# A change to a kernel

A Trainium2 kernel in raw Bass. Each change is traced through the code before it is run; then its result is given, and at the end why.

## The inputs

From the reference program:

~~~python
D_MODEL = 1024
BATCH = 1
SEQ = 256
DEPTH = 1
CHUNK = 64
D_MIX = D_MODEL
N_GROUPS = 4
GROUP_W = D_MIX // N_GROUPS
HEAD_DIM = 64
FOX_HEADS = GROUP_W // HEAD_DIM
FOX_DH = HEAD_DIM
Q_BLOCK = 128
FOX_BIAS_INIT = 2.0
GDN_HEADS = GROUP_W // HEAD_DIM
GDN_DK = HEAD_DIM
GDN_DV = HEAD_DIM
GDN_CONV = 4
HG_HEADS = GROUP_W // HEAD_DIM
HG_DK = HEAD_DIM
HG_DV = HEAD_DIM
HG_KW = HG_HEADS * HG_DK
GLA_HEADS = GROUP_W // HEAD_DIM
GLA_DV = HEAD_DIM
GLA_DK = HEAD_DIM // 2
GLA_KW = GLA_HEADS * GLA_DK
GLA_RANK = 16
GLA_NORM = 16.0
LA_BLOCK = 16
D_FF = ((8 * D_MODEL // 3 + 255) // 256) * 256
FFN_CONV = 3
EPS = 1e-6
IN_SIZES = (
    3 * GROUP_W, FOX_HEADS,
    3 * GROUP_W, GDN_HEADS, GDN_HEADS, GROUP_W,
    HG_KW, HG_KW, GROUP_W, GROUP_W,
    2 * GLA_KW, GROUP_W, GLA_RANK, GROUP_W,
)
IN_COLS = sum(IN_SIZES)
A_HEADS = 8
A_HEAD_DIM = 64
A_WIDTH = A_HEADS * A_HEAD_DIM
MOBA_BLOCK = 256
MOBA_TOPK = 3
MOBA_Q_CHUNK = 32
B_HEADS = 8
B_NOPE = 64
B_ROPE = 32
def setup_inputs(seed=0):
    out = dict(first_inputs(seed))
    for name, value in second_inputs(seed + 1).items():
        if name != "x":
            out[name + "_2"] = value
    return out
def setup_inputs(seed=0):
    import zlib
    import numpy as np
    out = dict(_drawn_inputs(seed))
    spreads = {}
    factors = {'fox_b_f': 19.006,
     'gla_b_gk': 4.737,
     'ffn_conv_b': 4.253,
     'mix_norm_g_2': 8.0,
     'q_norm_g_2': 8.0,
     'kv_norm_g_2': 8.0,
     'ffn_norm_g_2': 43.766,
     'final_norm_g_2': 7.497}
    for name, (base, spread) in spreads.items():
        noise = np.random.default_rng([zlib.crc32(name.encode()), seed]).standard_normal(out[name].shape)
        drawn = base * np.exp(spread * noise) if base else spread * noise
        out[name] = jnp.asarray(drawn.astype(out[name].dtype))
    for name, factor in factors.items():
        out[name] = (out[name] * factor).astype(out[name].dtype)
    return out
~~~

## The kernel

This version passes the check below. Parts that the changes do not touch are left out, as marked.

~~~python
import itertools
import math
import numpy as np
import concourse.bass as bass
from concourse import mybir
F32 = mybir.dt.float32
F16 = mybir.dt.float16
I32 = mybir.dt.int32
U32 = mybir.dt.uint32
ALU = mybir.AluOpType
ACT = mybir.ActivationFunctionType
AX = mybir.AxisListType
S = 256
D = 1024
EPS = 1e-6
BIG = 1e30
TWO_PI = 2.0 * math.pi
PI_A = 6.28125
PI_B = 0.00193500518798828125
PI_C = TWO_PI - PI_A - PI_B
# ... lines 21 to 29 stand in the diff
X_UP = 16.0
G_UP = 1024.0
FIRST_COLS = [
    ("gdn_b", 4), ("gdn_a", 4), ("fox_f", 4), ("gla_gk", 16), ("hg_f", 256),
    ("hg_q", 256), ("gla_q", 128), ("gla_k", 128),
    ("hg_i", 256), ("gla_v", 256),
    ("fox_q", 256), ("fox_k", 256),
    ("fox_v", 256), ("gdn_z", 256),
    ("hg_g", 256), ("gla_g", 256),
]
FIRST_AT = {}
_o = 0
for _n, _w in FIRST_COLS:
    FIRST_AT[_n] = _o
    _o += _w
NP1 = _o
FIRST_GROUPS = [284, 512, 512, 512, 512, 512]
SECOND_GROUPS = [512] * 7 + [416]
NP2 = 4000
CONST_AT = {}
def constant_block():
    p = np.arange(128)[:, None]
    f = np.arange(128)[None, :]
    parts = []
    def put(name, a):
        CONST_AT[name] = (sum(x.shape[1] for x in parts), a.shape[1])
        parts.append(np.ascontiguousarray(a, dtype=np.float32))
    put("ident", (p == f) * 1.0)
    put("tri", (p <= f) * 1.0)
    put("ones", np.ones((128, 128)))
    put("iota", np.tile(np.arange(128.0), (128, 1)))
    put("half", np.full((128, 16), -0.5))
    freq_a = np.float32(10000.0) ** (-np.arange(0, 64, 2, dtype=np.float32) / np.float32(64))
    freq_b = np.float32(10000.0) ** (-np.arange(0, 32, 2, dtype=np.float32) / np.float32(32))
    put("freq", np.tile(np.concatenate([freq_a, freq_b])[None, :], (128, 1)))
    causal = np.where(f <= p, 0.0, -BIG)
    put("causal", np.concatenate([causal, np.zeros((128, 128)), causal], 1))
    put("striu", (p > f) * 1.0)
    put("tri64", (p <= f) * (p // 64 == f // 64) * 1.0)
    put("bd64", (p // 64 == f // 64) * 1.0)
    put("gmask", np.where((p <= f) & (p // 64 == f // 64), 0.0, -BIG))
    put("hm64", (p // 64 == np.arange(2)[None, :]) * 1.0)
    put("hm32", (p // 32 == np.arange(4)[None, :]) * 1.0)
    for lev in range(7):
        b = 2 << lev
        h = b // 2
        same = p // b == f // b
        put(f"pair{lev}", same * (p % b < h) * (f % b >= h) * 1.0)
    for lev in range(7):
        b = 2 << lev
        h = b // 2
        same = p // b == f // b
        right = (f % b >= h) & (p % b >= h) & (p <= f)
        left = (f % b < h) & (p % b < h) & (p > f)
        put(f"span{lev}", same * (right | left) * 1.0)
    return np.concatenate(parts, 1)
CONSTS = constant_block()
NCONST = CONSTS.shape[1]
COLS = [("norm1", 8), ("norm2", 8), ("mix", 8), ("ffn", 8), ("qn", 2), ("kvn", 1), ("foxq", 1), ("foxk", 1),
        ("gconv", 24), ("fconv", 132), ("fbias", 44)]
COL_AT = {}
_o = 0
for _n, _w in COLS:
    COL_AT[_n] = (_o, _w)
    _o += _w
NCOLS = _o
ROWS = [("foxo", 64), ("gdno", 64), ("hgo", 64), ("glao", 64), ("alog", 4), ("dtb", 4), ("foxb", 4), ("glab", 128)]
ROW_AT = {}
_o = 0
for _n, _w in ROWS:
    ROW_AT[_n] = (_o, _w)
    _o += _w
NROWS = _o
class Sems(dict):
    def __init__(self, nc):
        super().__init__()
        self.nc = nc
    def __missing__(self, name):
        self[name] = self.nc.alloc_semaphore(name)
        return self[name]
# ... lines 110 to 135 left out
        b, _, n = self.of[use]
        return self.filled[b], n
    def free(self, *use):
        b, n, _ = self.of[use]
        return self.emptied[b], n
    def left(self, *use):
        b, n, _ = self.of[use]
# ... lines 143 to 158 left out
def memory(nc):
# ... lines 160 to 169 left out
    m.small = small = sbuf("small", 1024)
# ... lines 171 to 179 left out
    tempo = Arena(small, 0, 1024)
# ... lines 181 to 204 left out
    m.kn, m.kb, m.kg, m.qn, m.qi, m.ko, m.vb = (a.take(2, 256) for _ in range(7))
    m.kom = [a.take(2, 256) for _ in range(2)]
    m.knT, m.kbT, m.qnT, m.qiT = (a.take(8, 128) for _ in range(4))
    m.AD, m.QK = [None, None], [None, None]
    for i in range(2):
        m.AD[i], m.QK[i] = a.take(4, 128), a.take(4, 128)
    m.U, m.T, m.wT = ([x_[:, 4 * i:4 * i + 4, :] for i in range(2)] for x_ in (m.knT, m.kbT, m.qnT))
    spent = [x_.rearrange("p h n -> p (h n)") for x_ in m.AD]
    m.on_sq = {"gdn": spent[0].rearrange("p (t n) -> p t n", t=2)}
    m.u = [spent[1][:, 256 * i:256 * (i + 1)] for i in range(2)]
    m.gkT, m.wgk = a.take(256), a.take(128)
    m.xg = a.take(2, 128)
    m.la, m.q, m.qT, m.kT = {}, {}, {}, {}
    m.la["gla"], m.q["gla"], m.qT["gla"], m.kT["gla"] = a.take(2, 128), a.take(2, 128), a.take(1, 256), a.take(1, 256)
    m.la["hg"] = a.take(2, 256)
    opened = a.at
    m.kin, m.q["hg"] = a.take(2, 256), a.take(2, 256)
    m.qT["hg"], m.kT["hg"] = a.take(2, 256), a.take(2, 256)
    squared = a.at
    m.fox_sq = a.take(2, 512)
    m.qT["fox"], m.kT["fox"] = a.take(8, 128), a.take(8, 128)
    m.crow = a.take(4, 256)
    m.kTm, m.AT, m.E, m.Q, m.Kl, m.XT, m.o = {}, {}, {}, {}, {}, {}, {}
    m.gate = {"gla": P1(m, "gla_g"), "hg": P1(m, "hg_g")}
    lent = Arena(m.ring, 2 * SLOT, 5 * SLOT)
    early = Arena(t, mixers_at - 1536, mixers_at)
    for n, nb, turned in (("gla", 1, squared), ("hg", 2, opened)):
        m.kTm[n] = Arena(t, turned, turned + 1024).take(4, 256)
        m.AT[n] = [lent.take(4, 128) for _ in range(2)]
        m.E[n] = [early.take(nb, 256) for _ in range(2)]
        m.Q[n] = [a.take(nb, 256) for _ in range(2)]
        at = lent.at
        m.Kl[n] = [lent.take(4, 256) for _ in range(2)]
        last = Arena(m.ring, at, lent.at)
        m.XT[n] = last.take(4, 128)
        last.take(512)
        m.o[n], m.on_sq[n] = last.take(2, 256), last.take(2, 256)
    m.o["gdn"] = m.qn
    m.o["fox"] = a.take(2, 256)
    m.sc, m.pt = {}, {}
    m.on_sq["fox"] = t[:, a.at:a.at + 512].rearrange("p (t n) -> p t n", t=2)
    m.sc["fox"], m.pt["fox"] = [a.take(384) for _ in range(3)], [a.take(384) for _ in range(3)]
    a = Arena(t, 0, 512)
    rot = m.rot = a.take(2, 2, 48)
    m.cos, m.sin = rot[:, 0], rot[:, 1]
    m.ang, m.kk, m.posf = a.take(2, 48), a.take(2, 48), a.take(2)
    a = Arena(t, 512, END)
    m.ah, m.al = (a.take(22 * 128).bitcast(F16).rearrange("p (c n) -> p c n", c=22) for _ in range(2))
    m.us = [a.take(2, 256) for _ in range(4)]
    m.MT = a.take(8, 256)
    assert a.at == 10240
    m.hh, m.hl = (halves(12288 + 1024 * i).rearrange("p (c n) -> p c n", c=8) for i in range(2))
    m.bufs = [split_buffers(14336)]
    a = Arena(t, 512, END)
    m.P2 = a.take(2, NP2)
    m.rtmp = [a.take(512) for _ in range(4)]
    m.YA, m.YB = a.take(2, 512), a.take(2, 512)
    m.qT["moba"], m.kT["moba"] = a.take(16, 128), a.take(16, 128)
    m.sc["moba"], m.pt["moba"] = [a.take(384) for _ in range(3)], [a.take(384) for _ in range(3)]
    m.lat_sq = [a.take(2, 256), a.take(2, 128)]
    m.qT["mla"], m.kT["mla"] = a.take(16, 128), a.take(16, 128)
    m.cT = a.take(3, 256)
    m.QN, m.KV, m.KF = a.take(2, 768), a.take(2, 1024), a.take(2, 768)
    m.sc["mla"], m.pt["mla"] = [a.take(384) for _ in range(3)], [a.take(384) for _ in range(3)]
    m.o["moba"], m.o["mla"] = m.YA, m.YB
    m.gates = m.P2[:, :, 1952:4000]
    def f16(ap, *shape):
        ap = ap.bitcast(F16)
        if len(shape) == 2:
            return ap.rearrange("p (a b) -> p a b", a=shape[0])
        if len(shape) == 3:
            return ap.rearrange("p (a b c) -> p a b c", a=shape[0], b=shape[1])
        if len(shape) == 4:
            return ap.rearrange("p (a b c d) -> p a b c d", a=shape[0], b=shape[1], c=shape[2])
        return ap
    spare = m.ring[:, 4 * SLOT:5 * SLOT]
    lent = m.ring[:, 3 * SLOT:4 * SLOT]
    m.answers = t[:, 0:32768].rearrange("p (j n) -> p j n", n=256)
    at0, _ = CONST_AT["causal"]
    a = Arena(m.cst, at0, NCONST)
# ... lines 285 to 291 stand in the diff
    ht = m.HT.rearrange("p c n -> p (c n)")
    m.halves_h, m.halves_l = ([f16(b_[:, 1024 * i:1024 * (i + 1)]) for b_ in (x_, spare, ht)] for i in range(2))
    a = Arena(t, 32768, END)
    m.oh1 = [f16(a.take(512), 4, 128, 2) for _ in range(2)]
    m.oh2 = [f16(lent[:, 1024 * k:1024 * (k + 1)], 2, 4, 128, 2) for k in range(2)]
    m.bufs.append(split_buffers(11264))
    a = Arena(t, 19968, 32768)
    m.qq = a.take(16, 256)
    m.sl = [a.take(16, 128) for _ in range(2)]
    m.s2 = [a.take(128) for _ in range(2)]
    m.top = [a.take(16, 16) for _ in range(2)]
    m.idx = [a.take(16, 16) for _ in range(2)]
    m.idf = [a.take(16, 16) for _ in range(2)]
    m.best = [a.take(8, 16) for _ in range(2)]
    m.pos = [a.take(8, 16) for _ in range(2)]
    m.cand = m.qq[:, 0:8, :]
    m.c2 = [a.take(256) for _ in range(2)]
    m.pa, m.pf = a.take(2, 128), a.take(2, 128)
    m.selidx = [a.take(2, 128) for _ in range(2)]
    m.slot_gate = [a.take(8, 16) for _ in range(2)]
    m.gsum = a.take(8)
    m.eq = [m.qq[:, 8:16, :].rearrange("p a (b n) -> p (a b) n", n=16),
            m.sl[0].rearrange("p a (b n) -> p (a b) n", n=16)]
    m.res, m.junk, m.X_back = whole(0), whole(2 * D), whole(4 * D)
    m.final_gain = t[:, 6 * D:7 * D]
    return m
def K(m, name):
    a, n = CONST_AT[name]
    return m.cst[:, a:a + n]
def C(m, name, i=0, n=1):
    a, _ = COL_AT[name]
    return m.cols[:, a + i:a + i + n]
def R(m, name):
    a, n = ROW_AT[name]
    return m.rows[:, a:a + n]
def P1(m, name):
    at = FIRST_AT[name]
    return m.P1[:, :, at:at + dict(FIRST_COLS)[name]]
def heads(ap, w=64):
    return ap.rearrange("p t (h w) -> p t h w", w=w)
def over(sc, w=64):
    return sc.unsqueeze(3).broadcast_to([128, sc.shape[1], sc.shape[2], w])
def four(ap):
    return ap.rearrange("p (h n) -> p h n", h=4)
class Loads:
    def __init__(self, d, ring, s):
        self.ring, self.s = ring, s
        self.src, self.at = [], {}
        def part(name, flat, sizes):
            self.at[name] = len(self.src)
            at = 0
            for n in sizes:
                self.src.append(flat[at:at + 128 * n].rearrange("(p n) -> p n", p=128))
                at += 128 * n
        part("w_in_t", d["w_in_t"], [2048] * 3)
        part("w_in_n", d["w_in_n"], [4 * w for w in FIRST_GROUPS for _ in range(2)])
        part("w_out", d["w_out_n"], [2048] * 4)
        part("w_up", d["w_up_t"], [2048] * 22)
        part("w_down", d["w_down_n"], [2048] * 11)
        part("w_in2", d["w_in2_n"], [4 * w for w in SECOND_GROUPS for _ in range(2)])
        part("w_a", d["w_a_n"], [2048] * 2)
        part("w_b", d["w_b_n"], [2048] * 2)
        part("w_out2", d["w_out2_n"], [2048] * 4)
        part("w_query", d["w_query_t"], [2048] * 8)
        part("sub", d["sub_t"], [2048])
        self.k = [i % NSLOTS for i in range(len(self.src))]
        self.u, self.v = {}, {}
        for q in range(64):
            self.u[q] = len(self.src)
            self.src.append(d["expert_u"][q])
            self.k.append(q % 3)
        for q in range(64):
            self.v[q] = len(self.src)
            self.src.append(d["expert_v"][q])
            self.k.append((1, 2, 0, 3)[q % 4])
        self.nth = [self.k[:i + 1].count(k) for i, k in enumerate(self.k)]
        self.before = [max((j for j in range(i) if self.k[j] == k), default=None) for i, k in enumerate(self.k)]
    def slot(self, i):
        k = self.k[i]
        return self.ring[:, k * SLOT:k * SLOT + self.src[i].shape[1]]
# ... lines 372 to 375 left out
def by_turns(*gens):
    live = list(gens)
    while live:
        for g in list(live):
            try:
                next(g)
# ... lines 382 to 385 left out
    for _ in by_turns(*gens):
# ... lines 387 to 390 left out
def projection_and_openings(first, mixers):
    for i, _ in enumerate(first):
        yield
        if i in OPENINGS:
            next(mixers[OPENINGS[i]])
            yield
def first_mixers(gdn, first, mixers):
    side = itertools.chain(projection_and_openings(first, mixers), by_turns(*mixers))
    for n, _ in enumerate(gdn):
        for _ in range(2 if n < 18 else 1):
            next(side, None)
    for _ in side:
        pass
def conv_and_first(conv, first):
    for _ in range(3):
        next(conv)
    for _ in range(4):
        next(first)
# ... lines 409 to 411 left out
def tensor_program(k):
    pe, s, m, ps, ld = k.nc.tensor, k.s, k.m, k.ps, k.ld
# ... lines 414 to 430 left out
    def three(out_, stat, mov, start, stop, between=None):
        pe.matmul(out_, stat[0], mov[0], start=start, stop=False)
        if between:
            next(between, None)
        pe.matmul(out_, stat[0], mov[1], start=False, stop=False)
        if between:
            next(between, None)
# ... lines 438 to 458 left out
    def project_split(name, hT, widths, first, order):
        for g, t in order:
# ... lines 461 to 463 left out
            for c in range(8):
# ... lines 465 to 467 left out
                mov = [x_.rearrange("p (c n) -> p c n", n=w)[:, c % 4, :] for x_ in k.split_buffer(j, 4 * w)]
                mm = three(b[:, 0:w], [x_[:, c, ts_] for x_ in hT], mov, c == 0, c == 7)
            mm.then_inc(ps.fill(name, g, t), 1)
            yield
    def products_split(name, n, hT, first, nth):
        for i in range(n):
            j = first + i
            w = [x_.rearrange("p (c n) -> p c n", c=8) for x_ in k.split_buffer(j, 2048)]
            b = ps.take(pe, name, i)
            pe.wait_ge(s["split_lo"], j + 1)
            for at, tokens in ((0, 128), (128, 128)) if i == 0 else ((0, 256),):
# ... lines 479 to 482 left out
                for kk in range(2):
                    for c in range(8):
                        mm = three(b[:, kk * 256 + at:kk * 256 + at + tokens],
                                   [x_[:, c, kk * 128:(kk + 1) * 128] for x_ in w],
                                   [x_[:, c, at:at + tokens] for x_ in hT], c == 0, c == 7)
# ... lines 488 to 796 left out
    for n, _ in enumerate(project("out", m.MT, [512, 512], ld.at["w_out"], order=by_tiles(0, 2))):
# ... lines 798 to 801 left out
    def down(q, tiles):
        w = [x_.rearrange("p (c n) -> p c n", c=2) for x_ in k.split_buffer(SPLIT_OF["w_down"] + q, 2048)]
        for c in range(2):
            kk = 2 * q + c
            for t in tiles:
                for hf in range(2):
                    mm = three(xb[2 * t + hf][:, :], [x_[:, kk, t * 128:(t + 1) * 128] for x_ in (m.ah, m.al)],
                               [x_[:, c, hf * 512:(hf + 1) * 512] for x_ in w], kk == 0, kk == 21)
# ... lines 810 to 825 left out
    for _ in range(2):
        next(proj2)
# ... lines 828 to 896 left out
    for n, _ in enumerate(project("out2", HT, [512, 512], ld.at["w_out2"], order=by_tiles(0, 2))):
# ... lines 898 to 922 left out
    def expert_in(q):
        kk = (q - WHOLE) % 3
        w_h, w_l = (x_[kk].rearrange("p (j c n) -> p j c n", j=2, c=8) for x_ in (m.halves_h, m.halves_l))
        b = ps.take(pe, "u", q)
        between = gates(q - LATE) if 0 <= q - LATE < 32 else iter(())
        pe.wait_ge(s["expert_lo"], q - WHOLE + 1)
# ... lines 929 to 933 left out
        for _ in between:
# ... lines 935 to 942 left out
    def gates(g):
        oh1, oh2 = m.oh1[g % 2], m.oh2[g % 2]
        for hf in range(2):
            b = ps.take(pe, "G", g, hf, evictions=2)
            if hf == 0:
                pe.wait_ge(s["one_hots"], g + 1)
            for i in range(4):
                for part in range(2):
                    mm = pe.matmul(b[:, i * 128:(i + 1) * 128], oh1[:, 2 * hf + i // 2, :, i % 2],
                                   oh2[:, part, 2 * hf + i // 2, :, i % 2],
                                   start=(part == 0), stop=(part == 1))
                    if (i, part) == (3, 1):
                        mm.then_inc(ps.fill("G", g, hf), 1)
                    yield
    for q in range(64):
        if q < WHOLE:
# ... lines 959 to 961 left out
        if q in SLOTS_AFTER:
            slots(SLOTS_AFTER.index(q))
    acc = [ps.take(pe, "acc", i, hold=True, counted=False) for i in range(4)]
    for q in range(64):
        kk = (64 - WHOLE + q) % 3
        pe.wait_ge(s["expert_lo"], 64 - WHOLE + q + 1)
        pe.wait_ge(s["w_lo"], q + 1)
        w_h, w_l = (x_[kk].rearrange("p (j n) -> p j n", j=2) for x_ in (m.halves_h, m.halves_l))
        order = [(j, t) for j in range(2) for t in range(2)]
        for j, t in order if q < 63 else sorted(order, key=lambda o: o[1]):
            for hf in range(2):
                cs = slice(hf * 512, (hf + 1) * 512)
                ts_ = slice(t * 128, (t + 1) * 128)
                mm = three(acc[2 * t + hf][:, :], (m.Wh[q % 2][:, j, ts_], m.Wl[q % 2][:, j, ts_]),
                           (w_h[:, j, cs], w_l[:, j, cs]), q == 0 and j == 0, q == 63 and j == 1)
            if q == 63 and (j, t) == (1, 0):
                mm.then_inc(s["v_done"], 1)
        mm.then_inc(s["v_done"], 1)
def vector_program(k):
    nv, s, m, ps, ld = k.nc.vector, k.s, k.m, k.ps, k.ld
# ... lines 982 to 1021 left out
    def h_lo(n, t):
        hi, lo = (m.xh, m.xl) if n == 3 else (m.hh, m.hl)
        for q in range(2):
            at = (slice(None), slice(4 * q, 4 * q + 4), slice(t * 128, (t + 1) * 128))
            nv.wait_ge(s["h_high"], 4 * (n - 1) + 2 * t + q + 1)
            nv.scalar_tensor_tensor(out=lo[at], in0=m.HT[at], scalar=X_UP, in1=hi[at],
                                    op0=ALU.mult, op1=ALU.subtract).then_inc(s["h_split"], 1)
    def split_lo(j):
# ... lines 1030 to 1033 left out
        nv.scalar_tensor_tensor(out=lo, in0=ld.slot(i), scalar=W_UP, in1=hi,
                                op0=ALU.mult, op1=ALU.subtract).then_inc(s["split_lo"], 1)
# ... lines 1036 to 1063 left out
        nv.scalar_tensor_tensor(out=dst, in0=x, scalar=-1.0, in1=x, op0=ALU.mult,
                                op1=ALU.min).then_inc(s["soft_in"], 1)
    def log_sigmoid(n, dst, x):
        nv.wait_ge(s["soft_ln"], n)
        return nv.scalar_tensor_tensor(out=dst, in0=x, scalar=0.0, in1=dst, op0=ALU.min, op1=ALU.subtract)
# ... lines 1069 to 1149 left out
    def gdn():
# ... lines 1151 to 1165 left out
        nv.scalar_tensor_tensor(out=g, in0=sp, scalar=-1.0, in1=m.ea.unsqueeze(1).broadcast_to([128, 2, 4]),
                                op0=ALU.mult, op1=ALU.mult).then_inc(s["gdn_g"], 1)
# ... lines 1168 to 1178 left out
        nv.tensor_tensor(m.ek.rearrange("p t h -> p (t h)"), m.Gl, m.Gc, ALU.subtract).then_inc(s["gdn_ek"], 1)
# ... lines 1180 to 1194 left out
        for t in range(2):
            nv.wait_ge(*ps.full("gdn_dec", t))
            nv.tensor_tensor(m.Yb[t], four(ps.tile("gdn_dec", t)[:, :]),
                             m.Gc[:, 4 * t:4 * t + 4].unsqueeze(2).broadcast_to([128, 4, 128]),
                             ALU.subtract).then_inc(ps.empty("gdn_dec", t), 1)
# ... lines 1200 to 1217 left out
        for lev in range(1, 6):
            for t in range(2):
                yield
                if lev < 5:
                    use = ("gdn_tr", t, lev)
                    nv.wait_ge(*ps.full(*use))
                    nv.tensor_tensor(m.T[t], m.T[t], four(ps.tile(*use)[:, :]),
                                     ALU.subtract).then_inc(ps.empty(*use), 1)
                use = ("gdn_up", t, lev)
                nv.wait_ge(*ps.full(*use))
                nv.tensor_tensor(m.U[t], m.U[t], four(ps.tile(*use)[:, :]), ALU.subtract).then_inc(ps.empty(*use), 1)
# ... lines 1229 to 1234 left out
        for j in range(4):
            t = j // 2
            now, nxt = St[j % 2], St[(j + 1) % 2]
            if j:
# ... lines 1239 to 1245 left out
                nv.tensor_tensor(vn[j % 2], m.u[t], ps.tile("gdn_v", j)[:, 0:256],
                                 ALU.subtract).then_inc(ps.empty("gdn_v", j), 1)
# ... lines 1248 to 1374 left out
    def add_to_x(name, g, t):
        x_ = m.X[:, t, g * 512:(g + 1) * 512]
        nv.wait_ge(*ps.full(name, g, t))
        nv.tensor_tensor(x_, x_, ps.tile(name, g, t)[:, :], ALU.add).then_inc(ps.empty(name, g, t), 1)
# ... lines 1379 to 1405 left out
        for which, shift in ((0, 0.25), (1, 0.0)):
# ... lines 1407 to 1426 left out
    def act_lo(i):
        nv.wait_ge(s["act_hi"], i + 1)
        nv.scalar_tensor_tensor(out=m.al[:, i, :], in0=m.us[i % 4][:, 0, :], scalar=ACT_UP, in1=m.ah[:, i, :],
                                op0=ALU.mult, op1=ALU.subtract).then_inc(s["act_lo"], 1)
# ... lines 1431 to 1456 left out
    def add_tile(t):
        nv.wait_ge(*((s["down_first"], 1) if t == 0 else (s["down"], 11)))
        for hf in range(2):
            x_ = m.X[:, t, hf * 512:(hf + 1) * 512]
            use = ("down", 2 * t + hf)
            nv.scalar_tensor_tensor(out=x_, in0=ps.tile(*use)[:, :], scalar=1.0 / (W_UP * ACT_UP), in1=x_,
# ... lines 1463 to 1483 left out
    def rope(t, buf, n_heads, stride, at, half, f0):
# ... lines 1485 to 1488 left out
        tmp = [x_[:, 0:n_heads * half].rearrange("p (h w) -> p h w", w=half) for x_ in m.rtmp]
# ... lines 1490 to 1494 left out
        nv.tensor_tensor(x1, tmp[0], tmp[1], ALU.subtract)
# ... lines 1496 to 1598 left out
    def choose(t):
# ... lines 1600 to 1609 left out
        for h in range(0, 8, 2):
# ... lines 1611 to 1613 left out
            if h == 6:
                ins.then_inc(s["chosen"], 1)
            yield
    def name_slots(t):
        gate, best, pos, pa, pf = m.slot_gate[t], m.best[t], m.pos[t], m.pa, m.pf
        nv.wait_ge(s["chosen"], t + 1)
        nv.tensor_tensor(gate, best, best[:, :, 0:1].broadcast_to([128, 8, 16]),
                         ALU.subtract).then_inc(s["gate_in"], 1)
        pz = pos.rearrange("p h k -> p (h k)").bitcast(U32)
        nv.tensor_scalar(pa[:, 0, :].bitcast(U32), pz, 4, None, ALU.logical_shift_right)
        c = step(nv.tensor_scalar(pa[:, 1, :].bitcast(U32), pz, 15, None, ALU.bitwise_and))
        after(c)
        c = step(nv.tensor_copy(pf, pa.bitcast(U32)))
        iv = m.idf[t].rearrange("p (h s) k -> p h s k", s=2)
        yield
        eqh = [x_.rearrange("p (h k) a -> p h k a", h=8) for x_ in m.eq]
        places = K(m, "iota")[:, 0:16].unsqueeze(1).broadcast_to([128, 128, 16])
        if t == 0:
            for i in range(2):
                for q4 in range(4):
                    nv.wait_ge(*ps.free("sub", i, q4))
        for i in range(2):
            choice = pf[:, i, :].unsqueeze(2).broadcast_to([128, 128, 16])
            number = iv[:, :, i, :].unsqueeze(2).broadcast_to([128, 8, 16, 16])
            after(c)
            c = step(nv.tensor_tensor(m.eq[i], places, choice, ALU.is_equal))
            after(c)
            c = step(nv.tensor_tensor(eqh[i], eqh[i], number, ALU.mult))
            after(c)
            c = step(nv.tensor_reduce(m.selidx[t][:, i, :], m.eq[i], AX.X, ALU.add))
            yield
        nv.wait_ge(s["gate_exp"], t + 1)
        c = step(nv.tensor_reduce(m.gsum, gate, AX.X, ALU.add))
        after(c)
        c = step(nv.reciprocal(m.gsum, m.gsum))
        after(c)
        nv.tensor_tensor(gate, gate, m.gsum.unsqueeze(2).broadcast_to([128, 8, 16]),
                         ALU.mult).then_inc(s["slots_named"], 1)
        yield
    def slots_evicted(t):
        b = ps.tile("slots", t)
        sl_ = slice(t * 128, (t + 1) * 128)
        nv.wait_ge(*ps.full("slots", t))
        nv.tensor_copy(m.slots16[:, 0:2, sl_], b[:, 0:256].rearrange("p (k n) -> p k n", k=2))
        c = step(nv.tensor_scalar(m.slots16[:, 2, sl_], b[:, 256:384], G_UP, None, ALU.mult))
        after(c)
        nv.scalar_tensor_tensor(out=m.slots16[:, 3, sl_], in0=b[:, 256:384], scalar=G_UP, in1=m.slots16[:, 2, sl_],
                                op0=ALU.mult, op1=ALU.subtract).then_inc(ps.empty("slots", t), 1)
        yield
    second, naming = choose(1), [name_slots(0), name_slots(1)]
    chosen = all_of(choose(0), naming[0], itertools.islice(second, 2), slots_evicted(0), second, naming[1])
    def expert_lo(n):
        i, kk = k.expert(n), n % 3
        nv.wait_ge(s["expert_hi"], n + 1)
        nv.scalar_tensor_tensor(out=m.halves_l[kk], in0=ld.slot(i), scalar=W_UP, in1=m.halves_h[kk],
                                op0=ALU.mult, op1=ALU.subtract).then_inc(s["expert_lo"], 1)
    def one_hots(g):
        t0, oh1, oh2 = 8 * g, m.oh1[g % 2], m.oh2[g % 2]
        shape = [128, 4, 128, 2]
        numbers = m.iota2.unsqueeze(1).broadcast_to(shape)
        of = [m.slots16[:, i, t0:t0 + 8].rearrange("p (b n) -> p b n", b=4).unsqueeze(2).broadcast_to(shape)
              for i in range(4)]
        nv.wait_ge(*ps.free("slots", g // 16))
        if g >= 2:
            nv.wait_ge(*ps.full("G", g - 2, 1))
        c = step(nv.tensor_tensor(oh2[:, 0], numbers, of[1], ALU.is_equal))
        nv.tensor_tensor(oh1, numbers, of[0], ALU.is_equal)
        after(c)
        c = step(nv.tensor_tensor(oh2[:, 1], oh2[:, 0], of[3], ALU.mult))
        after(c)
        nv.tensor_tensor(oh2[:, 0], oh2[:, 0], of[2], ALU.mult).then_inc(s["one_hots"], 1)
    def weigh(g):
        n = 2 * k.answered(g)
        nv.wait_ge(*ps.free("u", k.answered(g) - 1))
        for hf in range(2):
            e = m.answers[:, 0:n, 8 * g + 4 * hf:8 * g + 4 * hf + 4]
            nv.wait_ge(*ps.left("G", g, hf))
            nv.scalar_tensor_tensor(out=e, in0=ps.tile("G", g, hf)[:, :].rearrange("p (t j) -> p j t", t=4)[:, 0:n, :],
                                    scalar=1.0 / G_UP, in1=e, op0=ALU.mult,
                                    op1=ALU.mult).then_inc(ps.empty("G", g, hf), 1)
    def weigh_late(q):
        n = k.gated(q)
        w = m.answers[:, 2 * q:2 * q + 2, 0:n]
        if n < 256:
            nv.wait_ge(s["late"], q - LATE + 1)
        else:
            nv.wait_ge(*ps.free("u", q))
# ... lines 1701 to 1728 stand in the diff
            w_lo(q + 2)
    ss = m.fin
    nv.wait_ge(s["x_back"], 32)
    for t in range(2):
        nv.wait_ge(s["v_done"], 64 + t)
        for hf in range(2):
            hs_ = slice(hf * 512, (hf + 1) * 512)
            nv.scalar_tensor_tensor(out=m.X_back[:, t, hs_], in0=ps.tile("acc", 2 * t + hf)[:, :], scalar=1.0 / W_UP,
                                    in1=m.X_back[:, t, hs_], op0=ALU.mult, op1=ALU.add).then_inc(s["x_final"], 1)
        s_ = ss[:, 2 * t:2 * t + 1]
        nv.wait_ge(s["final_squared"], t + 1)
        c = step(nv.tensor_tensor(s_, s_, ss[:, 2 * t + 1:2 * t + 2], ALU.add))
        after(c)
        variance(("final", t), s_, 1.0 / D)
        nv.wait_ge(s["rstd"], k.power["final", t])
        if t == 0:
            nv.wait_ge(s["final_gain_landed"], 16)
        nv.scalar_tensor_tensor(out=m.res[:, t, :], in0=m.X_back[:, t, :], scalar=s_, in1=m.final_gain,
                                op0=ALU.mult, op1=ALU.mult).then_inc(s["result"], 1)
def scalar_program(k):
    na, s, m, ps, ld = k.nc.scalar, k.s, k.m, k.ps, k.ld
    steps = [0]
    def step(ins):
        ins.then_inc(s["scalar_step"], 1)
        steps[0] += 1
        return steps[0]
    def after(n):
        na.wait_ge(s["scalar_step"], n)
    def phase(n):
        na.drain().then_inc(s["phase"], 1)
        na.wait_ge(s["phase"], 4 * n)
    def evict(use, dst, src, scale=None):
        na.wait_ge(*ps.full(*use))
        if scale is None:
            na.copy(dst, src).then_inc(ps.empty(*use), 1)
        else:
            na.activation(dst, src, ACT.Copy, scale=scale).then_inc(ps.empty(*use), 1)
    def norm_square(n, t, *added):
        for hf in range(2):
            na.wait_ge(*added[hf % len(added)])
            hs_ = slice(hf * 512, (hf + 1) * 512)
            ins = na.activation(m.xs[n][:, t, hs_], m.X[:, t, hs_], ACT.Square,
                                accum_out=m.ss[n][:, 2 * t + hf:2 * t + hf + 1])
        ins.then_inc(s["norm_squared"], 1)
    def norm_scaled(n, t):
        na.wait_ge(s["rstd"], k.power["norm", n, t])
        na.activation(m.xs[n][:, t, 0:512], m.X[:, t, 0:512], ACT.Copy,
                      scale=m.ss[n][:, 2 * t:2 * t + 1]).then_inc(s["norm_half_a"], 1)
    def norm_turned(n, t):
        b = ps.tile("norm", n, t, 0)
        na.wait_ge(*ps.full("norm", n, t, 0))
        for i in range(4):
            ins = na.activation(m.HT[:, i, t * 128:(t + 1) * 128], b[:, i * 128:(i + 1) * 128], ACT.Copy,
                                scale=C(m, ("norm1", "norm2", "mix", "ffn")[n], i))
        ins.then_inc(ps.empty("norm", n, t, 0), 1)
    def h_hi(n, t):
        hi = m.xh if n == 3 else m.hh
        for q in range(2):
            at = (slice(None), slice(4 * q, 4 * q + 4), slice(t * 128, (t + 1) * 128))
            na.wait_ge(*ps.free("norm", n, t, q))
            na.activation(hi[at], m.HT[at], ACT.Copy, scale=X_UP).then_inc(s["h_high"], 1)
    def split_hi(j, freed=None):
        i = k.split_load(j)
        hi, _ = k.split_buffer(j, ld.src[i].shape[1])
        na.wait_ge(*ld.landed(i))
        if freed:
            na.wait_ge(*freed)
        na.activation(hi, ld.slot(i), ACT.Copy, scale=W_UP).then_inc(s["split_hi"], 1)
    def soft(n, ap):
        na.wait_ge(s["soft_in"], n)
        c = step(na.activation(ap, ap, ACT.Exp))
        after(c)
        na.activation(ap, ap, ACT.Ln, bias=1.0).then_inc(s["soft_ln"], 1)
    def attention(p, n_heads, base):
        sums, mx, sc = m.sums[p], m.mx[p], m.sc[p]
        sem = "moba" if p == "fox" else p
        def scores(h):
            na.wait_ge(s[sem + "_max"], base + h + 1)
            for i, at in enumerate((slice(0, 128), slice(128, 384))):
                ins = na.activation(sc[h % 3][:, at], sc[h % 3][:, at], ACT.Exp, bias=mx[:, 2 * h + i:2 * h + i + 1],
# ... lines 1809 to 2036 left out
            for t in range(2):
                if t == 0:
                    use = ("proj2b", g - 4, t)
                    evict(use, m.P2[:, t, g * 512:g * 512 + w], ps.tile(*use)[:, 0:w])
                yield
    def moba():
        for n, dst in enumerate((m.qT["moba"], m.kT["moba"])):
            for i in (0, 2):
                use = ("moba_T", n, i)
                evict(use, dst[0:64, 4 * i:4 * i + 4, :], four(ps.tile(*use)[0:64, :]))
            yield
        yield from attention("moba", 8, 4)
    def latent():
        yield
        for t in range(2):
            evict(("lat_q", t, 0), m.QN[:, t, 0:384], ps.tile("lat_q", t, 0)[:, 0:384])
        yield
        for t in range(2):
            evict(("lat_kv", t, 0), m.KV[:, t, 0:512], ps.tile("lat_kv", t, 0)[:, :])
        yield
        yield
        na.wait_ge(*ps.full("lat_kv", 1, 1))
        for n, dst in enumerate((m.qT["mla"], m.kT["mla"])):
            for i in (0, 2):
                use = ("mla_T", n, i)
                evict(use, dst[0:96, 4 * i:4 * i + 4, :], four(ps.tile(*use)[0:96, :]))
        yield
        yield from attention("mla", 8, 0)
    run(second(), moba(), latent())
    for g in range(4):
        for t in range(2):
            na.wait_ge(*ps.free("proj2b", g, t))
    na.activation(m.gates, m.gates, ACT.Sigmoid).then_inc(s["gates"], 1)
    phase(2)
    for p, at in (("moba", 0), ("mla", 4)):
        use = (p, "y_T", 0)
        evict(use, m.HT[:, at:at + 4, 0:128], four(ps.tile(*use)[:, :]))
    phase(3)
    whole_T("merged_T", m.HT)
    added_and_normed("out2", 3, 41)
    for i in range(8):
        if i % 2 == 0:
            evict(("query", i), m.qq[:, 2 * i:2 * i + 2, :],
                  ps.tile("query", i)[:, :].rearrange("p (k n) -> p k n", k=2), UN)
        if 45 + i < 49:
            split_hi(45 + i, ps.full("query", i))
    phase(4)
    for t in range(2):
        for q4 in range(4):
            use = ("sub", t, q4)
            evict(use, m.sl[t][:, 4 * q4:4 * q4 + 4, :], four(ps.tile(*use)[:, :]))
    def expert_hi(n):
        i, kk = k.expert(n), n % 3
        na.wait_ge(*ld.landed(i))
        if n == 0:
            na.wait_ge(s["x_kept"], 32)
        elif n == 2:
            na.wait_ge(*ps.full("u", WHOLE - 1))
        elif 3 <= n < 67 - WHOLE:
            na.wait_ge(*ps.full("u", n - 3 + WHOLE))
        elif n >= 67 - WHOLE:
            na.wait_ge(s["v_done"], n - 66 + WHOLE)
        na.activation(m.halves_h[kk], ld.slot(i), ACT.Copy, scale=W_UP).then_inc(s["expert_hi"], 1)
    def gelu(q):
        n = k.gated(q)
        src = ps.tile("u", q)[:, :].rearrange("p (j n) -> p j n", j=2)
        scale = 1.0 if q < WHOLE else UN
        na.wait_ge(*ps.full("u", q))
        if n:
            if q - LATE >= 2:
                na.wait_ge(s["late_weighed"], q - LATE - 1)
            ins = na.activation(m.late[q % 2][:, :, 0:n], src[:, :, 0:n], ACT.Gelu, scale=scale)
            ins.then_inc(s["late"] if n < 256 else ps.empty("u", q), 1)
        if n < 256:
            ins = na.activation(m.answers[:, 2 * q:2 * q + 2, n:256], src[:, :, n:256], ACT.Gelu, scale=scale)
            ins.then_inc(ps.empty("u", q), 1)
    def keep_gates(g):
        n = 2 * k.answered(g)
        for hf in range(2):
            na.wait_ge(*ps.full("G", g, hf))
# ... lines 2117 to 2141 stand in the diff
        if q + 3 < 64:
            expert_hi(64 - WHOLE + q + 3)
    for t in range(2):
        for hf in range(2):
            hs_ = slice(hf * 512, (hf + 1) * 512)
            na.wait_ge(s["x_final"], 2 * t + hf + 1)
            ins = na.activation(m.junk[:, t, hs_], m.X_back[:, t, hs_], ACT.Square,
                                accum_out=m.fin[:, 2 * t + hf:2 * t + hf + 1])
        ins.then_inc(s["final_squared"], 1)
def gpsimd_program(k):
    ng, s, m, ps = k.nc.gpsimd, k.s, k.m, k.ps
    powers = [0]
    def phase(n):
        ng.drain().then_inc(s["phase"], 1)
        ng.wait_ge(s["phase"], 4 * n)
    def power(ap, name=None):
        n = ap.shape[-1]
        powers[0] += 1
        assert name is None or k.power[name] == powers[0], name
        ng.wait_ge(s["variance"], powers[0])
        ng.tensor_tensor(ap, ap, K(m, "half")[:, 0:n], ALU.pow).then_inc(s["rstd"], 1)
    def flat(ap):
        return ap.rearrange("p t h -> p (t h)")
    with k.nc.allow_non_contiguous_dma(reason="positions to partitions"):
        ng.dma_start(m.positions.bitcast(I32),
                     k.d["positions"].rearrange("b (t p) -> p (b t)", p=128)).then_inc(s["positions_landed"], 16)
    ng.wait_ge(s["consts_landed"], 32)
    for t in range(2):
        power(m.ss[0][:, 2 * t:2 * t + 1])
    ng.wait_ge(s["rest_landed"], 32)
    def projection():
        for _ in range(24):
            yield
    def gdn():
        vv, kk_ = m.qkv[:, :, 512:768], m.qkv[:, :, 256:512]
        power(flat(m.gdn_rstd))
        yield
        yield
        ng.wait_ge(s["gdn_scales"], 1)
        ng.tensor_tensor(heads(m.kg), heads(kk_), over(m.s_kg), ALU.mult)
        ng.tensor_tensor(heads(m.ko), heads(kk_), over(m.s_ko), ALU.mult)
        ng.tensor_tensor(heads(m.vb), heads(vv), over(m.beta), ALU.mult).then_inc(s["gdn_pool_scaled"], 1)
        ng.wait_ge(s["gdn_pool_scaled"], 1)
        for j in range(2):
            ng.tensor_scalar(m.kom[j], m.ko, K(m, "bd64")[:, 64 * j:64 * j + 1], None,
                             ALU.mult).then_inc(s["gdn_pool_scaled"], 1)
        for _ in range(6):
            yield
        def pairs(t, lev):
            ng.tensor_tensor(m.offs[t][lev % 2], m.AD[t], K(m, f"pair{lev}").unsqueeze(1).broadcast_to([128, 4, 128]),
                             ALU.mult).then_inc(s[f"gdn_off{t}"], 1)
        for t in range(2):
            ng.wait_ge(*ps.free("gdn_AD", t, 1))
            pairs(t, 0)
            pairs(t, 1)
        for t in range(2):
            ng.wait_ge(s["gdn_U"], t + 1)
            pairs(t, 2)
        yield
        for lev in range(1, 6):
            for t in range(2):
                if lev <= 3:
                    ng.wait_ge(*ps.full("gdn_y", t, lev))
                    pairs(t, lev + 2)
                yield
                yield
        yield
        for _ in range(8):
            yield
        power(flat(m.on_rstd["gdn"]), ("out", "gdn"))
        yield
    def decayed(p, nb):
        hpb = 4 // nb
        def level_inputs(lev):
            kk = lev % 2
            ng.wait_ge(*ps.free(p, "span", lev))
            for h in (0, 2):
                ins = ng.tensor_tensor(m.Kl[p][kk][:, h, :], m.kTm[p][:, h, :], m.E[p][kk][:, h // hpb, :], ALU.mult)
            ins.then_inc(s[p + "_lev_pool"], 1)
        for i in range(2 * nb):
# ... lines 2222 to 2238 left out
        for _ in range(3):
# ... lines 2240 to 2243 left out
        for _ in range(3):
# ... lines 2245 to 2248 left out
        for _ in range(4):
            yield
        for _ in range(6):
# ... lines 2252 to 2255 left out
    for _ in range(4):
        next(first)
# ... lines 2258 to 2270 left out
        for _ in range(8):
            yield
    def moba():
        for _ in range(12):
# ... lines 2275 to 2282 left out
        for _ in range(3):
# ... lines 2284 to 2300 left out
    def choose(t):
# ... lines 2302 to 2306 left out
        else:
            ng.wait_ge(s["chosen"], 1)
# ... lines 2309 to 2318 left out
def sync_program(k):
    sp, s, m, ps, ld = k.nc.sync, k.s, k.m, k.ps, k.ld
# ... lines 2321 to 2331 left out
    read += [ps.full("u", q) if q < WHOLE else (s["expert_lo"], q - WHOLE + 1) for q in range(64)]
    read += [(s["expert_lo"], 64 - WHOLE + q + 1) for q in range(64)]
    for i, src in enumerate(ld.src):
# ... lines 2335 to 2340 left out
        if i == ld.v[40]:
            sp.wait_ge(s["v_done"], 30)
# ... lines 2343 to 2345 left out
        if i == ld.v[3]:
            sp.wait_ge(*ps.full("G", 31, 1))
# ... lines 2348 to 2358 left out
def program(nc, d, out):
# ... lines 2360 to 2363 left out
    k.ps = Banks(nc, k.s)
# ... lines 2365 to 2371 left out
    def split_buffer(j, n):
        bufs, i = (k.m.bufs[0], j) if j < 41 else (k.m.bufs[1], j - 41)
        return [x_[:, 0:n] for x_ in bufs[i % 4]]
    def expert(n):
        return k.ld.u[n + WHOLE] if n < 64 - WHOLE else k.ld.v[n - 64 + WHOLE]
    def answered(g):
        return LATE + g
    def gated(q):
        return 8 * min(32, max(0, q - LATE + 1))
# ... lines 2381 to 2461 left out
~~~

## The check

Each version is built for the chip and then run in the instruction-level simulator with its race detector on. The run must end, and the outputs must be finite and agree with the reference within bounds. A version can fail by a data race, a semaphore race, a deadlock, NaN or inf, wrong values, a read of memory that it has not written, or a refusal by the build. The simulator fills memory that was never written with NaN and refuses most reads of bytes that still belong to an earlier tile.

## Change 1, to the kernel above

~~~diff
--- before.py
+++ after.py
@@ -21,9 +21,10 @@
 ROUND = 12582912.0
 SLOT = 2048
 NSLOTS = 5
-WHOLE = 8
+WHOLE = 5
 LATE = 31
-SLOTS_AFTER = (12, 29)
+SLOTS_AFTER = (11, 30)
+EXP_AFTER = (8, 27)
 OPENINGS = {4: 0, 5: 0, 6: 0, 8: 1, 9: 1, 10: 1, 13: 2, 14: 2, 15: 2, 16: 2}
 W_UP = 64.0
 ACT_UP = 4.0
@@ -285,7 +286,8 @@
     m.xh, m.xl = (f16(a.take(1024), 8, 256) for _ in range(2))
     late = [a.take(512), small[:, 0:512]]
     m.late = [x_.rearrange("p (j n) -> p j n", j=2) for x_ in late]
-    m.Wh, m.Wl = ([f16(late[i][:, 256 * k:256 * (k + 1)], 2, 256) for k in range(2)] for i in range(2))
+    m.Wh, m.Wl = ([f16(x_[:, 256 * k:256 * (k + 1)], 2, 256) for k in range(2)]
+                  for x_ in (late[0], small[:, 512:1024]))
     m.slots16 = f16(small[:, 512:1024], 4, 256)
     m.iota2 = f16(m.cst[:, 128:256], 128, 2)
     x_ = m.X.rearrange("p t n -> p (t n)")
@@ -1701,28 +1703,30 @@
         for hf in range(2):
             nv.wait_ge(*ps.free("G", n // 8 - 1, hf))
         nv.tensor_tensor(w, w, m.late[q % 2][:, :, 0:n], ALU.mult).then_inc(s["late_weighed"], 1)
+    def w_lo(n):
+        nv.wait_ge(s["w_hi"], n + 1)
+        nv.tensor_tensor(m.Wl[n % 2], m.answers[:, 2 * n:2 * n + 2, :], m.Wh[n % 2], ALU.subtract).then_inc(s["w_lo"], 1)
     nv.tensor_copy(m.iota2, K(m, "iota").unsqueeze(2).broadcast_to([128, 128, 2])).then_inc(s["iota"], 1)
-    for _ in range(12):
+    for _ in range(11):
         next(chosen)
     expert_lo(0)
     expert_lo(1)
     nv.wait_ge(s["iota"], 1)
     for q in range(WHOLE, 64):
         expert_lo(q + 2 - WHOLE)
-        next(chosen, None)
+        if q % 8 != 7:
+            next(chosen, None)
         if q == SLOTS_AFTER[1] + 1:
             next(slots_evicted(1))
         if 0 <= q + 1 - LATE < 32:
             one_hots(q + 1 - LATE)
         if 0 <= q - LATE < 32:
             weigh(q - LATE)
+        if q == 63:
+            w_lo(0)
+            w_lo(1)
         if q >= LATE:
             weigh_late(q)
-    def w_lo(n):
-        nv.wait_ge(s["w_hi"], n + 1)
-        nv.tensor_tensor(m.Wl[n % 2], m.answers[:, 2 * n:2 * n + 2, :], m.Wh[n % 2], ALU.subtract).then_inc(s["w_lo"], 1)
-    w_lo(0)
-    w_lo(1)
     for q in range(64):
         if q + 2 < 64:
             expert_lo(64 - WHOLE + q + 2)
@@ -2117,25 +2121,27 @@
             na.activation(m.answers[:, n:128, 8 * g + 4 * hf:8 * g + 4 * hf + 4],
                           ps.tile("G", g, hf)[:, :].rearrange("p (t j) -> p j t", t=4)[:, n:128, :],
                           ACT.Copy, scale=1.0 / G_UP).then_inc(ps.empty("G", g, hf), 1)
+    def w_hi(n):
+        if n >= 2:
+            na.wait_ge(s["v_done"], n - 1)
+        na.copy(m.Wh[n % 2], m.answers[:, 2 * n:2 * n + 2, :]).then_inc(s["w_hi"], 1)
     for q in range(64):
+        if q == 63:
+            na.wait_ge(s["late_weighed"], 63 - LATE)
+            for hf in range(2):
+                na.wait_ge(*ps.free("G", 31, hf))
+            w_hi(0)
+            w_hi(1)
         gelu(q)
         for t in range(2):
-            if q == SLOTS_AFTER[t] - 3:
+            if q == EXP_AFTER[t]:
                 na.wait_ge(s["gate_in"], t + 1)
                 na.activation(m.slot_gate[t], m.slot_gate[t], ACT.Exp).then_inc(s["gate_exp"], 1)
         if 0 <= q - LATE < 32:
             keep_gates(q - LATE)
         if q >= WHOLE - 3:
             expert_hi(q + 3 - WHOLE)
-    def w_hi(n):
-        if n >= 2:
-            na.wait_ge(s["v_done"], n - 1)
-        na.copy(m.Wh[n % 2], m.answers[:, 2 * n:2 * n + 2, :]).then_inc(s["w_hi"], 1)
     na.wait_ge(s["late_weighed"], 64 - LATE)
-    for hf in range(2):
-        na.wait_ge(*ps.free("G", 31, hf))
-    w_hi(0)
-    w_hi(1)
     for q in range(64):
         if q + 2 < 64:
             w_hi(q + 2)
~~~

### Trace

1. Hunks in order.
 - Constants: `WHOLE` 8→5, `SLOTS_AFTER` (12, 29)→(11, 30), new `EXP_AFTER` (8, 27).
 - Memory: `m.Wh` stays in `late[0]`. `m.Wl` moves from `late[1]` (`small[:, 0:512]`) to `small[:, 512:1024]`, the bytes of `m.slots16`.
 - Vector: `w_lo` is defined earlier, 11 steps of `chosen` run before the loop, the step is skipped when `q % 8 == 7`, and `w_lo(0)`, `w_lo(1)` move to q=63.
 - Scalar: `w_hi(0)`, `w_hi(1)` move before `gelu(63)` with their waits. The gate Exp is placed by `EXP_AFTER`.

2. Do all indices follow `WHOLE`=5? Split experts are n=0..58 for u[5..63] and n=59..122 for v.
 - Scalar `expert_hi(q+3-WHOLE)` starts at q=2 with n=0 and ends at q=63 with n=61. The last loop then issues 62 up to 59+63=122.
 - Vector issues n=0, 1, then q=5→2, q=63→60. The last loop starts at 61 and ends at 122.
 - Tensor reads `kk=(q-5)%3` with `expert_lo` ≥ q-4, then `kk=(59+q)%3` with ≥ 60+q. Neither gap nor repeat appears.

3. Are the `halves_h` buffers free on reuse? The buffer of n was last used by n-3.
 - n=3 waits `full("u", 5)`, the reader of n=0. n=61 waits `full("u", 63)`, the reader of n=58. n=62 waits `v_done` ≥ 1, the reader of n=59. All match.
 - First fills: n=0 lies over X and waits `x_kept` 32. n=2 lies over HT and waits `full("u", 4)`, the last whole expert.
 - n=1 lies in ring slot 4. The loads before the experts number 3+12+4+22+11+16+2+2+4+8=84, so `sub` is load 84, in slot 84%5=4. Scalar has evicted all eight `("sub", t, q4)` products first, so the readers are finished.

4. Can the earlier demand for `x_kept` hang? Scalar wants it at q=2. Whole experts 0..4 need no `expert_lo`, and u[5..7] reuse slots freed by whole experts 2..4. The first expert load that needs `expert_lo` is u[8]. The line issuing the `x_kept` transfers is left out. A cycle needs it placed at u[8] or later, and nothing printed says so.

5. Where do the steps of `chosen` land? `name_slots` has 4 yields and `slots_evicted` has 1. Part of `choose` is left out, so its count C must be inferred. In the old code step s fell at q=s-5 in the loop. C=12 puts `slots_named` for t=0 at step 16 (q=11) and for t=1 at step 33 (q=28), each just before slots at 12 and 29. The fit on both supports C=12.

6. New timetable with C=12.
 - Eleven steps come first, then q=5→12, 6→13, 7 skipped, 8→14, 9→15, 10→16, 11→17, 12→18, 13→19.
 - `gate_in` 1 is at q=6. Scalar Exp follows `gelu(8)`, which needs `expert_lo` ≥ 4, issued at vector q=6. Vector waits `gate_exp` 1 at q=10. No cycle.
 - `slots(0)` follows tensor q=11, which needs `expert_lo(6)` from vector q=9, and names from q=10. Its eviction is at vector q=13.
 - Skips at 15 and 23 give q=26→30 (`gate_in` 2) and q=29→33. Exp after `gelu(27)` needs `expert_lo(22)`, issued at vector q=25. The wait at q=29 is met.
 - `slots(1)` follows tensor q=30 and needs `expert_lo(25)` from vector q=28. Eviction is at vector q=31.

7. Does later `slots(1)` leave enough time for its consumers? `one_hots(0)` at vector q=30 waits only for slots 0. `one_hots(16)` is at q=46, well after q=31. Could tensor q=31 wait for the slots bank while vector waits for tensor? At q=31 vector runs `expert_lo(28)` and then evicts slots 1 before `one_hots(1)` and `weigh(0)`. The eviction depends only on tensor q=30, so it comes free.

8. Do writes to `m.answers` now hit live choosing buffers? These buffers start at column 19968 = 39·512, so gelu q<39 stays below. `keep_gates(0)` writes rows 62..127, columns 15872 and up, for the first tokens, and so reaches into `selidx`, which `slots(1)` is expected to read. It waits `full("G", 0, hf)`. Those products are issued in tensor q=31, after `slots(1)`, and the Trainium skill's tensor engine page says matmuls complete in program order. `name_slots(1)` ended at vector q=29, before `slots(1)`. The skipped steps do not push it past 31.

9. `w_hi(0)` and `w_hi(1)` before `gelu(63)` write `late[0]`. The last reader is `weigh_late(62)`. `late_weighed` rises once per q from 31, so q=62 makes it 32, and the wait is for 63-31=32. `gelu(63)` uses `late[1]`, now separate from both Wh and Wl; this is why Wl had to move.

10. Are `answers` rows 0..3 final then? `weigh(31)` runs at vector q=62 over tokens 248..255, rows 0..123. Scalar waits `free("G", 31, hf)`, both halves, with two evictions counted, so that product is in. Its own `keep_gates(31)` is at scalar q=62, touching rows 124..127 only. `gelu(63)` touches no row below 126. The data equals that of the former place.

11. Could q=63 hang? `w_hi` needs only vector q=62. Vector at 63 first runs `expert_lo(60)`, whose `expert_hi(60)` scalar issued at q=62. Then `w_lo` waits `w_hi` 1 and 2, issued before `gelu(63)`; tensor u63 needs `expert_lo(58)`, from vector q=61. Nothing closes a loop. `weigh_late(63)` with n=256 waits `free("u", 63)`, incremented by the gelu.

12. Wl over `slots16`: `one_hots(31)` at q=61 is the last reader. `w_lo(0)` waits `w_hi`, which waited for G 31, made from those one-hots, so the reads are over. Each Wl is 2·256 fp16 = 1024 bytes, 256 fp32 columns; two fill 512..1023 exactly. Reuse: `w_lo(2)` waits `w_hi` 3, which waits `v_done` 1, after the product that read buffer 0.

13. Does anything else live in `small[:, 512:1024]` at the end? `m.fin` is written while the t=1 products may still read Wl[1]. Its place is left out; a clash would need it inside the former `slots16` bytes. This stays unsettled, with no printed sign of it.

14. V loads: v[0], v[1], v[2] take slots 1, 2, 0 after u[61], u[62], u[63], released by `expert_lo` up to 59, issued at vector q=61. v[3] waits for G 31. The gelu scale switches at `WHOLE` as the tensor branch does.

15. Weighing: every index follows the constant and the timetable keeps its slack. The riskiest new access is `w_hi(0)` into `late[0]` with Wl over `slots16`, closed by `na.wait_ge(s["late_weighed"], 63 - LATE)` and the two `free("G", 31, hf)` waits. What remains is the unseen placement of `m.fin`, the `x_kept` transfers and the inferred C. The forecast is that it passes.

Verdict before the run: it passes the check (chance of passing: 84 in 100).

### Result

The version passed the check. It also gave the right result on a Trainium2 chip.

## Why change 1 passed

A near version failed with a data race:

~~~text
RaceCondition: Single-core race (core 0)
WRITE(arena) without proper synchronization with prior op READ(arena) which is PE instruction #4610, but this WRITE is only synchronized with PE instructions through #4609.
Prior Instruction I-5410 :  PE Matmult wait:S[slots_named]>=2 out=[dt.float32@bank1_set:[[512, 128], [1, 128]]] in=[dt.float32@cst_set:[[3270, 128], [1, 128]], dt.float32@arena_set+31744:[[33920, 128], [1, 128]]] start_tensor_calc=True stop_tensor_calc=True is_transpose=True tile_size=(128, 128) tile_position=(0, 0) 
[cut]
~~~

From that version to this one:

~~~diff
--- before.py
+++ after.py
@@ -24,5 +24,5 @@
 WHOLE = 5
 LATE = 31
-SLOTS_AFTER = (11, 31)
+SLOTS_AFTER = (11, 30)
 EXP_AFTER = (8, 27)
 OPENINGS = {4: 0, 5: 0, 6: 0, 8: 1, 9: 1, 10: 1, 13: 2, 14: 2, 15: 2, 16: 2}
~~~

The tightest place is the reuse of the choosing buffers as `m.answers`. By the takes in `memory`, from column 19968, `m.selidx[1]` occupies columns 31744 to 31999. `keep_gates(0)` on Scalar writes rows 62 to 127 of `m.answers`, columns 15872 and up, for the first tokens, so it lands there. Its guard is `na.wait_ge(*ps.full("G", g, hf))`, behind `gelu(31)` with `full("u", 31)`. Both cover PE work only through `expert_in(31)`, where the `G` products of g=0 are issued.

`SLOTS_AFTER = (11, 30)` puts `slots(1)` before that work. PE matmuls complete in program order (skill page), so the same waits cover its reads.

With 31, `slots(1)` follows `expert_in(31)`. The message fits: PE #4610, waiting `slots_named` >= 2, is a transpose reading 128 columns at arena 31744, while the write is synchronized only through #4609. The writer is not named; `keep_gates(0)` is likely. The rule that a write on another engine needs synchronization covering the earlier read comes from the message.

The trace in hindsight. The forecast was right. Step 8 decided it: it named `keep_gates(0)` over `selidx` and the order of `slots(1)` before the `G` products, which is what the near version breaks. The last step instead ranked `w_hi(0)` as the riskiest access; that one also holds, by 63-31=32 `late_weighed` increments. Step 3 has one wrong phrase: the sum 84 counts the loads before `sub`, so 85 loads stand before the experts; its index 84 and slot 84%5=4 for `sub` are right. Step 4 rested on the unseen place of the `x_kept` transfers, step 5 on an inferred C=12, and step 13 on the unseen place of `m.fin`. The pass settles all three for the simulator: no hang and no race appeared. It does not prove C=12. The right result on the chip is reported separately.

To carry over. When an index that schedules a PE reader moves in a kernel that reuses the reader's buffer, find the first later write over those columns on another engine, and check that the reader is issued before the PE instruction whose semaphore that write waits for.
